# A change to a kernel

A Trainium2 kernel in raw Bass for eight cores. Each change is traced through the code before it is run; then its result is given, and at the end why.

## The inputs

From the reference program:

~~~python
D_MODEL = 1024
BATCH = 1
SEQ = 2048
DEPTH = 1
CHUNK = 64
EPS = 1e-6
HG_WIDTH = D_MODEL // 2
HG_DK = 128
HG_DV = 128
HG_HEADS = HG_WIDTH // HG_DK
RW_WIDTH = D_MODEL - HG_WIDTH
RW_HEAD = 64
RW_HEADS = RW_WIDTH // RW_HEAD
RW_DECAY_LORA = 64
RW_A_LORA = 64
RW_GATE_LORA = 128
RW_GN_EPS = 64e-5
HG_COLS = 4 * HG_WIDTH
RW_COLS = 3 * RW_WIDTH + RW_DECAY_LORA + RW_A_LORA + RW_GATE_LORA
IN_COLS = HG_COLS + RW_COLS
D_FF = ((8 * D_MODEL // 3 + 255) // 256) * 256
kernel_name = 'hymba_hgrn2_rwkv7_hybrid_block'
_drawn_inputs = setup_inputs
def setup_inputs(seed: int = 0) -> dict:
    key = jax.random.key(seed)
    ks = jax.random.split(key, 24)
    f32 = jnp.float32
    nrm = lambda k, shape, s: jax.random.normal(k, shape, f32) * s
    return {
        'x': jax.random.normal(ks[0], (BATCH, SEQ, D_MODEL), f32),
        'norm1_w': 1.0 + nrm(ks[1], (DEPTH, D_MODEL), 0.05),
        'w_in': nrm(ks[2], (DEPTH, D_MODEL, IN_COLS), D_MODEL ** -0.5),
        'hg_lower_bounds': nrm(ks[3], (DEPTH + 1, HG_WIDTH), 0.1),
        'hg_norm_w': 1.0 + nrm(ks[4], (DEPTH, HG_WIDTH), 0.05),
        'rw_mix': jax.random.uniform(ks[5], (DEPTH, RW_COLS), f32),
        'rw_w0': jax.random.uniform(ks[6], (DEPTH, RW_WIDTH), f32, -5.0, -0.5),
        'rw_w2': nrm(ks[7], (DEPTH, RW_DECAY_LORA, RW_WIDTH), 0.1 * RW_DECAY_LORA ** -0.5),
        'rw_a0': nrm(ks[8], (DEPTH, RW_WIDTH), 0.5),
        'rw_a2': nrm(ks[9], (DEPTH, RW_A_LORA, RW_WIDTH), 0.5 * RW_A_LORA ** -0.5),
        'rw_g2': nrm(ks[10], (DEPTH, RW_GATE_LORA, RW_WIDTH), RW_GATE_LORA ** -0.5),
        'rw_k_k': 0.85 + nrm(ks[11], (DEPTH, RW_WIDTH), 0.05),
        'rw_k_a': 1.0 + nrm(ks[12], (DEPTH, RW_WIDTH), 0.05),
        'rw_r_k': nrm(ks[13], (DEPTH, RW_HEADS, RW_HEAD), 0.1),
        'rw_ln_w': 1.0 + nrm(ks[14], (DEPTH, RW_WIDTH), 0.05),
        'rw_ln_b': nrm(ks[15], (DEPTH, RW_WIDTH), 0.02),
        'w_out': nrm(ks[16], (DEPTH, D_MODEL, D_MODEL), D_MODEL ** -0.5),
        'norm2_w': 1.0 + nrm(ks[17], (DEPTH, D_MODEL), 0.05),
        'ffn_w1': nrm(ks[18], (DEPTH, D_MODEL, D_FF), D_MODEL ** -0.5),
        'ffn_w3': nrm(ks[19], (DEPTH, D_MODEL, D_FF), D_MODEL ** -0.5),
        'ffn_w2': nrm(ks[20], (DEPTH, D_FF, D_MODEL), D_FF ** -0.5),
        'final_norm_w': 1.0 + nrm(ks[21], (D_MODEL,), 0.05),
    }
def setup_inputs(seed=0):
    import zlib
    import numpy as np
    out = dict(_drawn_inputs(seed))
    spreads = {}
    factors = {'hg_lower_bounds': 8.0,
     'hg_norm_w': 2.844,
     'rw_w2': 8.0,
     'rw_k_k': 3.921,
     'rw_k_a': 2.761,
     'rw_ln_w': 3.086,
     'rw_ln_b': 7.759,
     'norm2_w': 2.686}
    for name, (base, spread) in spreads.items():
        noise = np.random.default_rng([zlib.crc32(name.encode()), seed]).standard_normal(out[name].shape)
        drawn = base * np.exp(spread * noise) if base else spread * noise
        out[name] = __import__('jax').numpy.asarray(drawn.astype(out[name].dtype))
    for name, factor in factors.items():
        out[name] = (out[name] * factor).astype(out[name].dtype)
    return out
~~~

## The kernel

This version passes the check below. Parts that the changes do not touch are left out, as marked.

~~~python
from contextlib import ExitStack
import concourse.bass as bass
from concourse import mybir
F32 = mybir.dt.float32
F32R = mybir.dt.float32r
I32 = mybir.dt.int32
ALU = mybir.AluOpType
ACT = mybir.ActivationFunctionType
AX = mybir.AxisListType
CORES = 8
P = 128
CHUNK = 64
BLOCK = 512
# ... lines 14 to 22 left out
class Stages:
    def __init__(self, sem, names, ahead=0):
        self.sem, self.names, self.ahead, self.next = sem, names.split(), ahead, 0
    def at(self, step, name):
        return (step + self.ahead) * len(self.names) + self.names.index(name) + 1
    def one(self, name):
        assert self.names[self.next] == name, (self.names[self.next], name)
        self.next = (self.next + 1) % len(self.names)
        return 1
# ... lines 32 to 34 left out
def split_hi(eng, hi, raw):
    return eng.activation(hi, raw, ACT.Copy)
def split_lo(eng, lo, raw, hi):
    return eng.tensor_tensor(lo, raw, hi.bitcast(F32), ALU.subtract)
# ... lines 39 to 44 left out
def preparation(nc, ctx, dims, consts, A):
    W, COL = dims["W"], dims["COL"]
    U = W // P
# ... lines 48 to 86 left out
    def vector_part(dve):
        dve.wait_ge(loaded, 16 * len(tables))
        made_step(dve, dve.tensor_scalar(cols("omm", 14), cols("mix", 14), -1.0, 1.0, ALU.mult, ALU.add))
        made_step(dve, dve.tensor_scalar(cols("omka"), cols("k_a"), -1.0, 1.0, ALU.mult, ALU.add))
# ... lines 91 to 95 left out
    def bounds_part(dve):
        dve.wait_ge(made_act, 1)
        made_step(dve, dve.tensor_tensor(cols("low1"), cols("low0"), cols("low1"), ALU.add))
        made_step(dve, dve.reciprocal(cols("low1"), cols("low1")))
        made_step(dve, dve.tensor_tensor(cols("lb"), cols("low0"), cols("low1"), ALU.mult))
        made_step(dve, dve.tensor_scalar(cols("oml"), cols("lb"), -1.0, 1.0, ALU.mult, ALU.add))
# ... lines 102 to 148 left out
def recur(nc, dims, consts, A, S, channels, rows):
    D, T, W, OWN, COL = dims["D"], dims["T"], dims["W"], dims["OWN"], dims["COL"]
# ... lines 151 to 159 left out
    UNITS = U = W // P
    H = W // 64
    RW0 = 4 * W
    LORA0 = RW0 + 3 * W
    LAST = NB - 1
    OWN0 = BLOCK - OWN
    SLOTS = 2
# ... lines 167 to 172 left out
    w_in = A["w_in"]
# ... lines 174 to 177 left out
    for b in range(NB):
        tile_used(b, "dwda", 0, LORA0)
        for p in range(UNITS):
            for kind, first in (("k", RW0 + W), ("v", RW0 + 2 * W), ("f", W), ("i", 2 * W)):
# ... lines 182 to 184 left out
    for p in range(UNITS):
        for kind, first in (("r", RW0), ("q", 0), ("g", 3 * W)):
# ... lines 187 to 192 left out
    def project_slots(s):
        b, p = s // UNITS, s % UNITS
        if s < STEPS:
            norm = "n0 d0 n1 d1 n2 d2 n3 d3 " if p == 0 else ""
            return ("first " + norm + "k0 k1 k2 k3 v0 v1 v2 v3 f0 f1 f2 f3 i0 i1 i2 i3").split()
# ... lines 198 to 219 left out
    with ExitStack() as ctx:
        def sb(name, shape, dt=F32):
            return ctx.enter_context(nc.sbuf_tensor("r_" + name, shape, dt))
        def sem(name):
            return ctx.enter_context(nc.semaphore("r_" + name))
        hT = rows.split
        raw = [rows.raw[:, i].rearrange("p (k c) -> p k c", k=KT) for i in range(SLOTS)]
        wt = [[sb(f"w_hi{i}", [P, KT, P], F32R), sb(f"w_lo{i}", [P, KT, P], F32R)] for i in range(SLOTS)]
# ... lines 228 to 235 stand in the diff
        m_own = sb("m_own", [P, OWN + 2])
        t = {k: sb("t_" + k, [P, BLOCK]) for k in "k e1 e2 cs dm dx qq ln kk kp ak".split()}
        to = {k: sb("own_" + k, [P, OWN]) for k in "r e s".split()}
# ... lines 239 to 244 stand in the diff
        bk_ch, v_ch, hg_ch = sb("bk_ch", [P, U, 2, P]), sb("v_ch", [P, U, P]), sb("hg_ch", [P, U, 2, P])
        bk = [sb(f"bk{i}", [P, 2, W]) for i in range(2)]
        uv = [sb(f"uv{i}", [P, 2, U, 2, 64]) for i in range(2)]
        sc = [sb(f"sc{i}", [P, 2, U, 64]) for i in range(2)]
        pf = [sb(f"pf{i}", [P, H, 64]) for i in range(2)]
        at = sb("at", [P, H, 64])
# ... lines 251 to 261 left out
        def was(buf, inner):
            return buf[:, :].rearrange(f"p (a b) -> p a b", b=inner)
        rho = [was(t["k"], P), was(t["e1"], P)]
        rk_ch = was(t["e2"], P)
# ... lines 266 to 272 stand in the diff
        oh = xt[:, :, :].rearrange("p (t k) c -> p t (k c)", k=D // BLOCK)
        bank = [ctx.enter_context(nc.psum_tensor(f"r_bank{i}", [P, 512], F32)) for i in range(8)]
        b4 = [b[:, :].rearrange("p (a b) -> p a b", a=4) for b in bank]
        b8 = [b[:, :].rearrange("p (a b) -> p a b", a=8) for b in bank]
        bp = [b[:, :].rearrange("p (a b c) -> p a b c", a=4, b=2) for b in bank]
        RU, NS, HK, RY, HO = 2, 3, 4, 5, 6
        SMALL = bank[7]
        ybank = [b8[g][:, 0:4] for g in range(2)]
        zbank = [b8[g][:, 4:8] for g in range(2)]
        half = [slice(g * U, (g + 1) * U) for g in range(2)]
        ROWS = [slice(0, 64), slice(64, 128)]
# ... lines 284 to 289 stand in the diff
        NADD = Stages(sem("norm_adds"), "a1 a2 a3 a", ahead=1)
# ... lines 291 to 298 stand in the diff
        RDVE = Stages(sem("rw_dve"), "k w1 cs dm dx a1 v mx kk alpha kappa beta", ahead=1)
        RPOOL = Stages(sem("rw_pool"), "ck cv sk sv t kp ak", ahead=1)
        HACT = Stages(sem("hg_act"), "ef nf sf lf qq ee dd i", ahead=1)
        HDVE = Stages(sem("hg_dve"), "f1 kf cs dm kt", ahead=1)
        GACT, GATE = Stages(sem("own_gate_act"), "mixg expg"), Stages(sem("own_gate_dve"), "pg g1 sdg")
        FACT, FPOOL = Stages(sem("own_factor_act"), "pp qq"), Stages(sem("own_factor_pool"), "kp")
# ... lines 305 to 320 left out
        BDVE = Stages(sem("b_dve"), "a0 m0 ha0 a1 m1 ha1", ahead=2)
# ... lines 322 to 347 left out
        (load_tables, make_constants, make_tables, make_bounds, make_exponentials), constants, tables_made = \
            preparation(nc, ctx, dims, consts, A)
        block = ctx.enter_context(nc.Block())
        @block.sync
        def _(sp):
            ahead = [0]
            def load_x(b):
                sp.wait_ge(NHI.sem, NHI.at(b - 1, "hi3"))
                sp.wait_ge(NLO.sem, NLO.at(b - 1, "lo3"))
                x_t = A["x_t"][:, b * BLOCK:(b + 1) * BLOCK].rearrange("(k p) t -> p k t", p=P)
# ... lines 358 to 386 left out
            def prefetch_slot(n, name):
                if name == "turn" and FIRST - 1 <= n < NT:
                    sp.wait_ge(WLO.sem, WLO.at(NW - 1, "w"))
                    rows.load(sp, A["w_out"], n - FIRST + 1, rows.raw)
            def project_slot(s, name):
# ... lines 392 to 396 left out
                if name == "k2" and p == 0 and b < LAST:
# ... lines 398 to 412 left out
            def load_a(n):
# ... lines 414 to 418 left out
                sp.dma_start(bk_ch[ROWS[1], :, :, :], rw[ROWS[1], :, 2:4]).then_inc(ldA, 16)
                for k in range(2):
                    sp.dma_start(bk_ch[ROWS[0], :, :, ROWS[1 - k]], rw[ROWS[0], :, 2:4, ROWS[k]]).then_inc(ldA, 16)
                sp.dma_start(v_ch[:, :, :], rw[:, :, 4]).then_inc(ldA, 16)
                if is_own(n):
# ... lines 424 to 429 left out
                    if n == FIRST:
                        sp.dma_start(g2[:, :], A["rw_g2"]).then_inc(loaded_o, 16)
                        for dst, src in ((lnw, A["rw_ln_w"]), (lnb, A["rw_ln_b"])):
# ... lines 433 to 446 left out
                if name == ("z32" if last_of_block or n + 2 == FIRST else "r1") and n + 2 < NT:
                    load_a(n + 2)
                if name == "n1" and 0 <= n + 1 < NT:
                    load_h(n + 1)
# ... lines 451 to 458 stand in the diff
                    if n >= -2 and n + 2 != FIRST:
                        mix_slot(n, name)
                    for q in ps:
                        project_slot(n + LEAD, q)
# ... lines 463 to 466 left out
        def _(pe):
            begin(pe, [NPE, RPE, APE, *GPE, BPE, OBPE])
            def mm(out, lhs, rhs, start=True, stop=True):
                return pe.matmul(out, lhs, rhs, start=start, stop=stop, skip_group_check=True)
            def A_turn(n):
# ... lines 472 to 474 left out
                for b, src, name in ((0, v_ch, "v"), (1, bk_ch[:, :, 0], "bk0")):
                    pe.wait_ge(GDVE[b].sem, GDVE[b].at(n - 1, "pfin"))
                    for u in range(U):
                        last = pe.transpose(b4[b][:, u], src[:, u], ident[:, :])
                    last.then_inc(APE.sem, APE.one(name))
            def A_turn1(n):
# ... lines 481 to 483 left out
                for u in range(U):
                    last = pe.transpose(b4[0][:, u], bk_ch[:, u, 1], ident[:, :])
                last.then_inc(APE.sem, APE.one("bk1"))
            def A_bonus(n):
                pe.wait_ge(AACT.sem, AACT.at(n, "bk0"))
                for u in range(U):
                    last = mm(bank[1][:, 2 * u:2 * u + 2], rk_ch[:, u], headsel[:, :])
                last.then_inc(OAPE.sem, OAPE.one("bonus"))
            def A_scores(n, s, c):
# ... lines 493 to 501 left out
                for u in range(U):
                    for par in range(2):
                        rows = slice(64 * par, 64 * par + 64)
                        for r in ROWS:
                            held = b4[0 if r == rows else 1]
                            last = mm(held[r, u, 0:64], bk_ch[rows, u, c, r], al[s][rows, u, t])
                            if is_own(n):
                                last = mm(held[r, u, 64:128], bk_ch[rows, u, c, r], rho[s][rows, u, t])
                last.then_inc(APE.sem, APE.one(f"sc{c}"))
            def A_y(n, l):
                i = LEVELS.index(l)
                pe.wait_ge(APOOL.sem, APOOL.at(n, f"b{l}"))
                for g in range(2):
# ... lines 515 to 518 left out
                    for u in range(U):
                        for r in ROWS:
                            last = mm(ybank[g][r, u], bl[(i + 1) % 2][r, g * U + u], ts[r, g * U + u])
                    last.then_inc(GPE[g].sem, GPE[g].one(f"y{l}"))
            def A_z(n, l):
                for g in range(2):
# ... lines 525 to 534 left out
                    for u in range(U):
                        for r in ROWS:
                            last = mm(zbank[g][r, u], turned[r, g * U + u], other[r, g * U + u])
                    last.then_inc(GPE[g].sem, GPE[g].one(f"z{l}"))
            def B_r(n, s, c):
# ... lines 540 to 547 left out
                for u in range(U):
                    for par in range(2):
                        mm(b8[RU][ROWS[1 - par], u], sc[s][ROWS[par], c, u], uv[s][ROWS[par], c, u, par], start=(u == 0), stop=False)
                pe.wait_ge(BDVE.sem, BDVE.at(n - 1 + c, f"m{1 - c}"))
                for u in range(U):
                    for par in range(2):
                        last = mm(b8[RU][ROWS[1 - par], u], al[s][ROWS[par], u, t], nst[ROWS[par], u], start=False)
                last.then_inc(BPE.sem, BPE.one(f"r{c}"))
                if is_own(n):
# ... lines 557 to 559 left out
                    for u in range(U):
                        for par in range(2):
                            mm(b8[RY][ROWS[1 - par], c * U + u], sc_own[s][ROWS[par], c, U + u], uv[s][ROWS[par], c, u, par],
                               start=(u == 0), stop=False)
                            last = mm(b8[RY][ROWS[1 - par], c * U + u], rho[s][ROWS[par], u, t], nst[ROWS[par], u],
                                      start=False, stop=False)
                    last.then_inc(OBPE.sem, OBPE.one(f"q{c}"))
            def B_u(n, s, c):
# ... lines 568 to 570 left out
                for u in range(U):
                    for r in ROWS:
                        last = mm(b8[RU][r, U + u], pf[s][r, c * U + u], rneg[r, c * U + u])
                last.then_inc(BPE.sem, BPE.one(f"u{c}"))
            def B_n(n, s, c):
# ... lines 576 to 580 left out
                for u in range(U):
                    for par in range(2):
                        last = mm(b8[NS][ROWS[par], u], bk[s][:, c, u * P + 64 * par:u * P + 64 * par + 64], uv[s][:, c, u, par])
                last.then_inc(BPE.sem, BPE.one(f"n{c}"))
            def B_y(n, s, c):
                for u in range(U):
                    for par in range(2):
                        last = mm(b8[RY][ROWS[1 - par], c * U + u], sc_own[s][ROWS[1 - par], c, u], uv[s][ROWS[1 - par], c, u, par],
                                  start=False)
                last.then_inc(OBPE.sem, OBPE.one(f"y{c}"))
            def H_scores(n):
                pe.wait_ge(OBDVE.sem, OBDVE.at(o(n) - 1, "on"))
                for u in range(U):
                    last = mm(b4[HO][:, u], hg_ch[:, u, 0], hg_own[:, u, 0])
                last.then_inc(OBPE.sem, OBPE.one("hs"))
            def H_turn(src, b, s, name):
                for u in range(U):
                    last = pe.transpose(b4[b][:, u], src[:, u], ident[:, :])
                last.then_inc(s.sem, s.one(name))
            def H_o(n):
# ... lines 601 to 603 left out
                for u in range(U):
                    last = mm(b4[HO][:, u], hsc[:, u], itok[:, u], start=(u == 0), stop=False)
                last.then_inc(OBPE.sem, OBPE.one("ho"))
            def H_u(n, c):
# ... lines 608 to 612 left out
                for u in range(U):
                    last = mm(b4[HK][:, u], ktok[rows, u], itok[rows, u])
                last.then_inc(BPE.sem, BPE.one(f"hu{c}"))
            def H_q(n, c):
                pe.wait_ge(BPOOL.sem, BPOOL.at(n - 1 + c, f"hm{1 - c}"))
                for u in range(U):
                    last = mm(b4[HO][64 * c:64 * c + 64, u], hg_own[:, u, 0, 64 * c:64 * c + 64], hst[:, u], start=False)
                last.then_inc(OBPE.sem, OBPE.one(f"o{c}"))
            def keep_warm(count):
                for _ in range(count):
                    mm(SMALL[:, 0:P], ones[:, :], ident[:, :])
            def bank_free(w):
# ... lines 625 to 627 left out
                if kind == "dwda":
                    pe.wait_ge(LDVE.sem, LDVE.at(b, "pa"))
# ... lines 630 to 643 left out
            def product(b, kind, u, part, parts, first=0):
# ... lines 645 to 652 left out
                for k in range(KT * part // parts, KT * (part + 1) // parts):
                    last = three_passes(pe, prod(w)[:, first:BLOCK], (wt[w % SLOTS][0][:, k], wt[w % SLOTS][1][:, k]),
                                        (hT[0][:, k, first:BLOCK], hT[1][:, k, first:BLOCK]), k == 0, k == KT - 1)
                if part == parts - 1:
                    last.then_inc(PROD.sem, PROD.one("w"))
            def norm_sums(b):
# ... lines 659 to 661 left out
                pe.matmul(SMALL[:, :], ones[:, :], sums[:, 0], start=True, stop=True).then_inc(NPE.sem, NPE.one("sum"))
            def project_slot(s, name):
                if s >= STEPS:
                    if name in own_names[:NW - W0]:
                        kind, p = (name, 0) if name == "dg" else (name[0], int(name[1]))
                        product(LAST, kind, p, 0, 1, OWN0 - 2 if kind in ("dg", "r") else OWN0)
                    return
                b, p = s // UNITS, s % UNITS
# ... lines 670 to 684 stand in the diff
                if name == "f0":
                    pe.wait_ge(RACT.sem, RACT.at(s, "ea"))
                    pe.wait_ge(RACT.sem, RACT.at(s, "sq"))
                    pe.matmul(SMALL[:, :], headsum[:, :], t["kk"][:, :], start=True, stop=True).then_inc(RPE.sem, RPE.one("ss"))
                if name[0] in "kvfi" and name != "first":
                    product(b, name[0], p, int(name[1]), 4)
            def mix_slot(n, name):
# ... lines 692 to 745 left out
                elif name == "y4" and full:
                    pe.wait_ge(loaded_o, 48)
                    pe.wait_ge(BACT.sem, BACT.at(n, "U11"))
                    mm(bank[RU][:, :], sdg, g2[:, :]).then_inc(OBPE.sem, OBPE.one("gate"))
                elif name == "z4" and full:
# ... lines 751 to 757 stand in the diff
                    if n >= -1:
                        mix_slot(n, name)
                    for q in ps:
                        project_slot(n + LEAD, q)
        @block.scalar
        def _(act):
            begin(act, [rows.HI, NHI, LACT, RACT, HACT, XACT, YACT, AACT, *GACTS, BACT, OBACT])
            act.preload_act_table_set(ONE_SET)
            ahead = [0]
            def copy(dst, src, s, name, scale=1.0):
                act.activation(dst, src, ACT.Copy, scale=scale).then_inc(s.sem, s.one(name))
# ... lines 769 to 776 left out
            def weights_up_to(w):
                while ahead[0] <= w:
# ... lines 779 to 782 left out
                    split_hi(act, wt[w_ % SLOTS][0][:, :, :], raw[w_ % SLOTS][:, :, :]).then_inc(WHI.sem, WHI.one("w"))
# ... lines 784 to 787 left out
                act.activation(e, e, ACT.Ln, bias=column(prm, COL["one"])).then_inc(s.sem, s.one(ln))
                act.wait_ge(s.sem, s.at(n, ln))
                exp(dst, e, s, stage, -1.0)
            def shifted(dst, src, mixcol, s, stage):
                act.activation(dst, src, ACT.Copy, scale=column(prm, mixcol)).then_inc(s.sem, s.one(stage))
# ... lines 793 to 800 left out
            def root(b):
                act.wait_ge(NPE.sem, NPE.at(b, "sum"))
                act.wait_ge(NSC.sem, NSC.at(b - 1, "x3"))
                act.activation(rstds[:, :], SMALL[:, :], ACT.Ln, scale=1.0 / D, bias=column(prm, COL["eps"]))\
# ... lines 805 to 807 left out
            def hi(b, j):
# ... lines 809 to 811 left out
                split_hi(act, hT[0][:, 2 * j:2 * j + 2, :], xt[:, 2 * j:2 * j + 2]).then_inc(NHI.sem, NHI.one(f"hi{j}"))
            def chunk_decays(unit, b, scale, s):
                at_ = slice(unit * NC + b * BC, unit * NC + (b + 1) * BC)
                exp(keepE[:, at_], t["cs"][:, CHUNK // 2::CHUNK], s, "ee", scale)
                exp(keepL[:, at_], t["dm"][:, CHUNK - 1::CHUNK], s, "dd", scale)
            def inputs(s):
# ... lines 818 to 822 left out
                act.activation(out["i"][:, :], prod(w)[:, :], ACT.Copy).then_inc(HACT.sem, HACT.one("i"))
# ... lines 824 to 849 left out
            def project_slot(s, name):
# ... lines 851 to 865 left out
                elif name == "k0" and p == 0:
# ... lines 867 to 870 left out
                    act.wait_ge(RPOOL.sem, RPOOL.at(s - 1, "sk"))
                    shifted(m["k"][:, 1:BLOCK + 1], prod(where[b, "dwda", 0])[:, :], COL["mix"] + 3 * UNITS, LACT, "mixa")
                elif name == "k1" and p == 0:
                    act.wait_ge(LDVE.sem, LDVE.at(b, "pa"))
# ... lines 875 to 881 stand in the diff
                    act.wait_ge(PROD.sem, PROD.at(where[b, "k", p], "w"))
                    act.wait_ge(RDVE.sem, RDVE.at(s - 1, "k"))
                    act.wait_ge(LDVE.sem, LDVE.at(b, "pa"))
                    act.wait_ge(RPOOL.sem, RPOOL.at(s - 1, "sk"))
                    act.wait_ge(LPOOL.sem, LPOOL.at(b, "sa"))
                    shifted(m["k"][:, 1:BLOCK + 1], prod(where[b, "k", p])[:, :], COL["mix"] + UNITS + p, RACT, "mk")
                elif name == "v1":
                    act.wait_ge(RPE.sem, RPE.at(s, "w"))
                    act.wait_ge(HDVE.sem, HDVE.at(s - 1, "kf"))
                    act.wait_ge(LDVE.sem, LDVE.at(b, "rec"))
                    exp(t["e1"][:, :], SMALL[:, :], RACT, "ew", -1.0, column(prm, COL["nw0"] + p))
                elif name == "v2":
# ... lines 894 to 896 left out
                    act.wait_ge(RPOOL.sem, RPOOL.at(s - 1, "ak"))
# ... lines 898 to 900 left out
                elif name == "v3":
                    act.wait_ge(RPE.sem, RPE.at(s, "a"))
                    act.wait_ge(RPOOL.sem, RPOOL.at(s - 1, "ak"))
                    exp(t["e2"][:, :], SMALL[:, :], RACT, "ea", -1.0, column(prm, COL["na0"] + p))
# ... lines 905 to 910 left out
                elif name == "f1":
                    act.wait_ge(RDVE.sem, RDVE.at(s, "a1"))
# ... lines 913 to 916 left out
                    exp(t["qq"][:, :], t["dm"][:, :], RACT, "qq", DECAY)
                    exp(t["dx"][:, :], t["dx"][:, :], RACT, "px", -DECAY)
                    if own:
                        act.wait_ge(NLO.sem, NLO.at(LAST, "lo3"))
                        exp(own_pp[:, p], t["dm"][:, OWN0:BLOCK], FACT, "pp", -DECAY)
# ... lines 922 to 943 left out
                elif name == "i3":
                    act.wait_ge(HDVE.sem, HDVE.at(s, "dm"))
                    act.wait_ge(RDVE.sem, RDVE.at(s, "beta"))
                    exp(t["qq"][:, :], t["dm"][:, :], HACT, "qq", -1.0)
                    chunk_decays(UNITS + p, b, 1.0, HACT)
                    if own:
                        exp(own_qq[:, p], t["dm"][:, OWN0:BLOCK], FACT, "qq", 1.0)
                weights_up_to(split_at(s, name))
            def mix_slot(n, name):
                s, t_, m_ = n % 2, (n + 1) % 2, n + 1
                ahead, now, full = m_ < NT, n >= 0, is_own(n)
                if ahead:
                    if name == "turn":
# ... lines 957 to 960 left out
                        for c in range(2):
                            for par in range(2):
                                copy(uv[t_][ROWS[par], c, :, par], bp[0][ROWS[c], :, par], AACT, f"v{c}{par}")
# ... lines 964 to 986 left out
                elif name == "u0":
                    act.wait_ge(BPE.sem, BPE.at(n, "u0"))
                    for par in range(2):
                        copy(uv[s][ROWS[1 - par], 0, :, par], b8[RU][ROWS[1 - par], U:2 * U], BACT, f"U0{par}")
# ... lines 991 to 1000 left out
                elif name == "u1":
                    act.wait_ge(BPE.sem, BPE.at(n, "u1"))
                    for par in range(2):
                        copy(uv[s][ROWS[1 - par], 1, :, par], b8[RU][ROWS[1 - par], U:2 * U], BACT, f"U1{par}")
                if not full:
                    return
                if name == "n1":
                    act.wait_ge(OBPE.sem, OBPE.at(o(n), "y1"))
                    for par in range(2):
                        act.activation(ry[ROWS[0], :, par], b8[RY][ROWS[1 - par], 0:U], ACT.Copy)
                    act.activation(ry[ROWS[1], :, 0], b8[RY][ROWS[1], U:2 * U], ACT.Copy)
                    copy(ry[ROWS[1], :, 1], b8[RY][ROWS[0], U:2 * U], OBACT, "ysb")
# ... lines 1013 to 1044 left out
        def _(dve):
# ... lines 1046 to 1068 left out
            def state(n, c):
# ... lines 1070 to 1072 left out
                tt(nst[:, :, :], nst[:, :, :], b8[NS][:, 0:U], ALU.add, BDVE, f"a{c}")
# ... lines 1074 to 1077 left out
            def add_h(n, c):
# ... lines 1079 to 1082 left out
                tt(hst[:, :, :], hst[:, :, :], b4[HK], ALU.add, BDVE, f"ha{c}")
            def total(dst, src, name):
                dve.tensor_reduce(dst, src, AX.X, ALU.add).then_inc(OBDVE.sem, OBDVE.one(name))
# ... lines 1086 to 1088 left out
            def weights_up_to(w):
                while ahead[0] <= w:
                    w_ = ahead[0]
                    dve.wait_ge(WHI.sem, WHI.at(w_, "w"))
                    split_lo(dve, wt[w_ % SLOTS][1][:, :, :], raw[w_ % SLOTS][:, :, :], wt[w_ % SLOTS][0][:, :, :])\
                        .then_inc(WLO.sem, WLO.one("w"))
                    ahead[0] += 1
            def unshift(dst, src, c, mm_, s, stage):
                dve.scalar_tensor_tensor(out=dst, in0=src, scalar=column(prm, COL["omm"] + c), in1=mm_,
                                         op0=ALU.mult, op1=ALU.add).then_inc(s.sem, s.one(stage))
            def one_plus(e, s, stage):
                dve.tensor_scalar(e, e, 1.0, None, ALU.add).then_inc(s.sem, s.one(stage))
# ... lines 1101 to 1108 left out
            def relative(s, n):
                cs = t["cs"][:, :].rearrange("p (c t) -> p c t", t=CHUNK)
                dve.wait_ge(s.sem, s.at(n, "cs"))
                dve.tensor_tensor(t["dm"][:, :].rearrange("p (c t) -> p c t", t=CHUNK), cs,
                                  cs[:, :, CHUNK // 2:CHUNK // 2 + 1].broadcast_to([P, BC, CHUNK]), ALU.subtract)\
                   .then_inc(s.sem, s.one("dm"))
            def scale(b, j):
                dve.wait_ge(NSQ.sem, NSQ.at(b, "rstd"))
                for k in (2 * j, 2 * j + 1):
                    last = dve.scalar_tensor_tensor(out=xt[:, k], in0=xt[:, k], scalar=column(prm, COL["nw1"] + k),
                                                    in1=rstds[:, :], op0=ALU.mult, op1=ALU.mult)
                last.then_inc(NSC.sem, NSC.one(f"x{j}"))
            def lo(b, j):
                dve.wait_ge(NHI.sem, NHI.at(b, f"hi{j}"))
                split_lo(dve, hT[1][:, 2 * j:2 * j + 2, :], xt[:, 2 * j:2 * j + 2], hT[0][:, 2 * j:2 * j + 2, :])\
# ... lines 1124 to 1140 left out
            def own_ended(w):
# ... lines 1142 to 1145 left out
                if kind == "r":
                    dve.wait_ge(XDVE.sem, XDVE.at(p, "r"))
                    dve.wait_ge(FACT.sem, FACT.at(UNITS - 1, "qq"))
                    dve.wait_ge(FPOOL.sem, FPOOL.at(UNITS - 1, "kp"))
# ... lines 1150 to 1161 left out
            def project_slot(s, name):
# ... lines 1163 to 1182 left out
                elif name == "k0" and p == 0:
                    dve.wait_ge(LACT.sem, LACT.at(b, "mixa"))
                    dve.wait_ge(LPOOL.sem, LPOOL.at(b, "ca"))
                    dve.wait_ge(RPOOL.sem, RPOOL.at(s - 1, "kp"))
                    unshift(t["k"][:, :], prod(where[b, "dwda", 0])[:, :], 3 * UNITS, m["k"][:, 0:BLOCK], LDVE, "pa")
                elif name == "k1" and p == 0:
                    dve.wait_ge(LACT.sem, LACT.at(b, "expa"))
                    one_plus(t["e1"][0:64, :], LDVE, "a1")
                    dve.wait_ge(LDVE.sem, LDVE.at(b, "a1"))
# ... lines 1192 to 1205 stand in the diff
                    cap(t["e1"][:, :], RDVE, "w1")
                elif name == "v3":
                    dve.wait_ge(RACT.sem, RACT.at(s, "sg"))
                    dve.wait_ge(HACT.sem, HACT.at(s - 1, "ee"))
                    dve.tensor_tensor_scan(t["cs"][:, :], resets[:, :], t["e1"][:, :], 0.0, ALU.mult, ALU.add)\
                       .then_inc(RDVE.sem, RDVE.one("cs"))
# ... lines 1212 to 1215 left out
                    dve.wait_ge(RDVE.sem, RDVE.at(s, "dm"))
                    dve.tensor_tensor(t["dx"][:, :], t["dm"][:, :], t["e1"][:, :], ALU.subtract).then_inc(RDVE.sem, RDVE.one("dx"))
                elif name == "f0":
                    dve.wait_ge(RACT.sem, RACT.at(s, "ea"))
                    cap(t["e2"][:, :], RDVE, "a1")
                elif name == "f1":
# ... lines 1222 to 1226 left out
                    dve.wait_ge(RPE.sem, RPE.at(s, "ss"))
                    dve.tensor_scalar(t["ln"][:, :], SMALL[:, :], KK_GUARD, None, ALU.max).then_inc(RDVE.sem, RDVE.one("mx"))
                elif name == "f3":
# ... lines 1230 to 1235 left out
                    dve.wait_ge(RPOOL.sem, RPOOL.at(s, "kp"))
                    key(1, t["kp"], "kappa")
                elif name == "i0":
                    dve.wait_ge(HACT.sem, HACT.at(s, "ef"))
                    cap(t["e1"][:, :], HDVE, "f1")
                    dve.wait_ge(RPOOL.sem, RPOOL.at(s, "ak"))
                    key(0, t["ak"], "beta")
                elif name == "i2":
# ... lines 1244 to 1246 left out
                    dve.tensor_scalar(out["kt"][:, :], t["e1"][:, :], column(prm, COL["noml"] + p), column(prm, COL["oml"] + p),
                                      ALU.mult, ALU.add).then_inc(HDVE.sem, HDVE.one("kf"))
                    dve.wait_ge(HACT.sem, HACT.at(s, "lf"))
                    dve.wait_ge(RACT.sem, RACT.at(s, "ee"))
                    dve.tensor_tensor_scan(t["cs"][:, :], resets[:, :], t["dx"][:, :], 0.0, ALU.mult, ALU.add)\
                       .then_inc(HDVE.sem, HDVE.one("cs"))
# ... lines 1253 to 1260 left out
            def mix_slot(n, name):
                s, t_, m_ = n % 2, (n + 1) % 2, n + 1
                ahead, now, full = m_ < NT, n >= 0, is_own(n)
                if ahead:
# ... lines 1265 to 1280 left out
                    elif name == "sc1":
# ... lines 1282 to 1287 left out
                        tt(pst[:, :, :], pst[:, :, :], eye[:, :].unsqueeze(1).broadcast_to([P, H, 64]), ALU.add, ADVE, "Pi")
# ... lines 1289 to 1320 left out
                elif name == "y4":
# ... lines 1322 to 1324 left out
                    dve.scalar_tensor_tensor(out=ry8, in0=ystat.unsqueeze(2).broadcast_to([P, H, 64]), scalar=-1.0 / 64,
                                             in1=ry8, op0=ALU.mult, op1=ALU.add).then_inc(OBDVE.sem, OBDVE.one("ymu"))
# ... lines 1327 to 1335 left out
                elif name == "z16":
                    flat = ry[:, :, :, :].rearrange("p a b c -> p (a b c)")
                    dve.wait_ge(OBDVE.sem, OBDVE.at(o(n), "yn"))
                    tt(flat, flat, lnw[:, :], ALU.mult, OBDVE, "yw")
                    dve.wait_ge(OBDVE.sem, OBDVE.at(o(n), "yw"))
                    dve.wait_ge(OAPOOL.sem, OAPOOL.at(o(n), "bv"))
                    tt(ry[:, :, :, :], ry[:, :, :, :], bv[s], ALU.add, OBDVE, "yb")
                elif name == "y32":
                    dve.wait_ge(OBDVE.sem, OBDVE.at(o(n), "yb"))
                    dve.wait_ge(OBPE.sem, OBPE.at(o(n), "gate"))
                    tt(oh[:, o(n), W:D].rearrange("p (a b) -> p a b", a=H), b8[RU], ry8, ALU.mult, OBDVE, "gy")
                    dve.wait_ge(OBACT.sem, OBACT.at(o(n), "oe"))
                    tt(oh[:, o(n), 0:W].rearrange("p (a b) -> p a b", a=U), b4[HO], orstd.unsqueeze(2).broadcast_to([P, U, P]),
# ... lines 1349 to 1372 left out
        def _(pool):
# ... lines 1374 to 1416 left out
            def project_slot(s, name):
# ... lines 1418 to 1429 left out
                elif name == "k1":
                    pool.wait_ge(RDVE.sem, RDVE.at(s - 1, "k"))
                    pool.wait_ge(LDVE.sem, LDVE.at(b, "pa"))
# ... lines 1433 to 1441 left out
                elif name == "f2":
# ... lines 1443 to 1445 left out
                    if s > step(LAST, 0):
                        pool.wait_ge(FPOOL.sem, FPOOL.at(p - 1, "kp"))
                    pool.wait_ge(*tables_made)
                    pool.tensor_scalar(t["kp"][:, :], t["e2"][:, :], column(prm, COL["k_a"] + p), column(prm, COL["omka"] + p),
                                       ALU.mult, ALU.add).then_inc(RPOOL.sem, RPOOL.one("t"))
                    pool.wait_ge(RPOOL.sem, RPOOL.at(s, "t"))
                    pool.tensor_tensor(t["kp"][:, :], t["k"][:, :], t["kp"][:, :], ALU.mult).then_inc(RPOOL.sem, RPOOL.one("kp"))
                elif name == "f3":
                    if b == LAST:
                        pool.wait_ge(RPOOL.sem, RPOOL.at(s, "kp"))
                        pool.wait_ge(NLO.sem, NLO.at(LAST, "lo3"))
                        pool.tensor_scalar(own_kp[:, p], t["kp"][:, OWN0:BLOCK], column(prm, COL["r_k"] + p), None, ALU.mult)\
                            .then_inc(FPOOL.sem, FPOOL.one("kp"))
                    pool.wait_ge(RDVE.sem, RDVE.at(s, "kk"))
                    pool.wait_ge(RDVE.sem, RDVE.at(s - 1, "beta"))
                    pool.tensor_tensor(t["ak"][:, :], t["kk"][:, :], t["e2"][:, :], ALU.mult).then_inc(RPOOL.sem, RPOOL.one("ak"))
# ... lines 1462 to 1505 left out
class Rows:
    G = 256
    EARLY = 3
    def __init__(self, nc, ctx, D):
        self.D, self.GT = D, self.G // P
        self.raw = ctx.enter_context(nc.sbuf_tensor("rows_raw", [P, self.GT, D], F32))
# ... lines 1512 to 1520 left out
        before = q - 1 if q < self.EARLY else q - 2
# ... lines 1522 to 1526 left out
    def split_hi(self, eng, q, raw):
        count = sum(self.slot(i) == self.slot(q) for i in range(q + 1))
        eng.wait_ge(self.loaded[self.slot(q)], 16 * count)
        split_hi(eng, self.place[q % 2][0], raw[:, :, :]).then_inc(self.HI.sem, self.HI.one("dn"))
    def split_lo(self, eng, q, raw):
        eng.wait_ge(self.HI.sem, self.HI.at(q, "dn"))
        split_lo(eng, self.place[q % 2][1], raw[:, :, :], self.place[q % 2][0]).then_inc(self.LO.sem, self.LO.one("dn"))
def feed(nc, dims, consts, A, own, rows, out):
    D, DF, OT, COL = dims["D"], dims["F"], dims["OWN"] // P, dims["COL"]
    KT = D // P
    G = rows.G
    GROUPS = DF // G
# ... lines 1539 to 1542 left out
    OUTS = KT // GT
    ROWS = OUTS + GROUPS
    with ExitStack() as ctx:
        def sb(name, shape, dt=F32):
            return ctx.enter_context(nc.sbuf_tensor("f_" + name, shape, dt))
        def sem(name):
            return ctx.enter_context(nc.semaphore("f_" + name))
# ... lines 1550 to 1561 left out
        bank = [ctx.enter_context(nc.psum_tensor(f"f_bank{i}", [P, BLOCK], F32)) for i in range(8)]
# ... lines 1563 to 1580 left out
        def _(sp):
# ... lines 1582 to 1593 left out
            sp.dma_start(x[:, :, :], A["x"].rearrange("(t p) d -> p t d", p=P)).then_inc(loaded_x, 16)
            sp.dma_start(norm2_row, A["norm2_w"].partition_broadcast(P)).then_inc(loaded_n, 16)
            sp.dma_start(norm_row, A["final_norm_w"].partition_broadcast(P)).then_inc(loaded_n, 16)
# ... lines 1597 to 1674 left out
        def _(act):
            begin(act, [WHI, SACT, HACT])
            act.preload_act_table_set(ONE_SET)
            def split_up(g):
                act.wait_ge(loaded_up[g % RAW], (g // RAW + 1) * 32)
                act.wait_ge(UPE.sem, UPE.at(g - 2, "u1"))
                split_hi(act, up[g % 2][0][:, :, :, :], up_raw[g % RAW][:, :, :, :]).then_inc(WHI.sem, WHI.one("up"))
# ... lines 1682 to 1730 left out
        def _(dve):
# ... lines 1732 to 1784 left out
            for i in range(OT):
                dve.wait_ge(DPE.sem, DPE.at(ROWS - 1, f"d{i}"))
# ... lines 1787 to 1791 left out
def hymba(nc, A, out):
    D, T = A["x_t"].shape
    OWN = T // CORES
    W = D // 2
    U = W // P
# ... lines 1797 to 1804 left out
    A = dict(A)
    A["x"] = A["x"][0]
    for name in ("w_in", "rw_w2", "rw_a2", "rw_g2", "w_out", "ffn_w1", "ffn_w3", "ffn_w2"):
        A[name] = A[name][0]
    S = {
        "rw": nc.dram_tensor("s_rw", (NT, P, U * 6, P), F32).ap(),
        "hg": nc.dram_tensor("s_hg", (NT, P, U * 4, P), F32).ap(),
        "sdg": nc.dram_tensor("s_sdg", (OWN // P, P, 1, P), F32).ap(),
    }
    with ExitStack() as ctx:
        def sb(name, shape, dt=F32):
            return ctx.enter_context(nc.sbuf_tensor(name, shape, dt))
# ... lines 1817 to 1826 left out
def kernel(**inputs):
# ... lines 1828 to 1832 left out
    _, T, D = x.shape
# ... lines 1834 to 1852 left out
~~~

## The check

Each version is built for the chip and then run in the instruction-level simulator with its race detector on. The run must end, and the outputs must be finite and agree with the reference within bounds. A version can fail by a data race, a semaphore race, a deadlock, NaN or inf, wrong values, a read of memory that it has not written, or a refusal by the build. The simulator fills memory that was never written with NaN and refuses most reads of bytes that still belong to an earlier tile.

## Change 1, to the kernel above

~~~diff
--- before.py
+++ after.py
@@ -228,8 +228,8 @@
         xt = channels
         sums, squares = sb("sums", [P, 2, BLOCK]), sb("squares", [P, 2, BLOCK])
         rstds = sb("rstds", [P, BLOCK])
-        lora2 = sb("lora2", [P, W])
-        tda = sb("tda", [P, BLOCK])
+        w2hi, a2hi, lora2 = (sb(k, [P, W], F32R) for k in ("w2_hi", "a2_hi", "lora2"))
+        xw, xa = sb("xw", [P, BLOCK], F32R), sb("xa", [P, BLOCK], F32R)
         resets = sb("resets", [P, BLOCK])
         carry = sb("carry", [P, 16])
         m = {k: sb("m_" + k, [P, BLOCK + 1]) for k in "kv"}
@@ -239,6 +239,7 @@
         out = {k: sb("out_" + k, [P, BLOCK]) for k in ("al", "v", "kt", "i")}
         out_own = {k: sb("out_own_" + k, [P, OWN]) for k in ("rh", "rk")}
         out_bk = sb("out_bk", [P, BC, 2, CHUNK])
+        lora_raw = t["kp"]
         keepE, keepL = sb("keep_E", [P, 2 * U * NC]), sb("keep_L", [P, 2 * U * NC])
         own_pp, own_kp, own_qq = (xt[:, 2 * i:2 * i + 2].rearrange("p k (u t) -> p (k u) t", t=OWN) for i in range(3))
         al = [sb(f"al{i}", [P, U, P]) for i in range(2)]
@@ -266,7 +267,7 @@
         hg_own = sums[:, :, :].rearrange("p k (a t) -> p (k a) t", t=P).rearrange("p (u k) t -> p u k t", k=2)
         sc_own = [out_bk[:, :, :, :].rearrange("p (c h) k t -> p c (h k) t", c=2),
                   squares[:, :, :].rearrange("p c (h t) -> p c h t", h=H)]
-        g2, lnw, lnb = lora2, t["cs"], t["dm"]
+        g2, lnw, lnb = t["ak"], t["cs"], t["dm"]
         sdg = resets[:, 0:P]
         bv = [t[k][:, :].rearrange("p (u h t) -> p u h t", u=U, h=2) for k in ("dx", "qq")]
         hsc, gtok, sq = was(t["ln"], P), was(t["kk"], P), t["kp"][:, :]
@@ -284,6 +285,7 @@
         def prod(w):
             return bank[5 + w % 2]
         loaded_c, loaded_o, ready, masks_made = sem("loaded_consts"), sem("loaded_own_consts"), sem("ready"), sem("masks_made")
+        lora_hi, lora_lo = sem("lora_hi"), sem("lora_lo")
         loaded_x = [sem(f"loaded_x{i}") for i in range(PAIRS)]
         loaded_w = [sem(f"loaded_w{i}") for i in range(SLOTS)]
         NSQ = Stages(sem("norm_squares"), "s0 s1 s2 s3 ln rstd")
@@ -291,8 +293,8 @@
         NPE, NSC = Stages(sem("norm_sums"), "sum", ahead=1), Stages(sem("norm_scale"), "x0 x1 x2 x3", ahead=1)
         NHI, NLO = Stages(sem("norm_hi"), "hi0 hi1 hi2 hi3", ahead=1), Stages(sem("norm_lo"), "lo0 lo1 lo2 lo3", ahead=1)
         WHI, WLO, PROD = Stages(sem("split_hi"), "w"), Stages(sem("split_lo"), "w"), Stages(sem("product"), "w")
-        LACT = Stages(sem("lora_act"), "mixa expa copya", ahead=1)
-        LDVE = Stages(sem("lora_dve"), "pa a1 rec tanh", ahead=1)
+        LACT = Stages(sem("lora_act"), "mixa expa copya hiw", ahead=1)
+        LDVE = Stages(sem("lora_dve"), "pa a1 rec tanh loa low", ahead=1)
         LPOOL = Stages(sem("lora_pool"), "ca sa", ahead=1)
         RPE = Stages(sem("rw_pe"), "w a ss", ahead=1)
         RACT = Stages(sem("rw_act"), "mk ew lw sg sq ea mv la a qq px ln inv ee dd", ahead=1)
@@ -451,8 +453,8 @@
             load_x(0)
             loads_up_to(SLOTS - 1)
             load_tables(sp)
-            sp.dma_start(lora2[0:64, :], A["rw_w2"]).then_inc(loaded_c, 16)
-            sp.dma_start(lora2[64:128, :], A["rw_a2"]).then_inc(loaded_c, 16)
+            sp.dma_start(lora_raw[0:64, :], A["rw_w2"]).then_inc(loaded_c, 16)
+            sp.dma_start(lora_raw[64:128, :], A["rw_a2"]).then_inc(loaded_c, 16)
             loads_up_to(2 * SLOTS - 1)
             for n in range(-LEAD, NT):
                 for name, ps in slots(n):
@@ -670,15 +672,17 @@
                 if name[0] == "d":
                     product(b, "dwda", 0, int(name[1]), 4)
                 if name == "v0":
-                    pe.wait_ge(LACT.sem, LACT.at(b, "copya"))
-                    pe.wait_ge(LDVE.sem, LDVE.at(b, "tanh"))
+                    pe.wait_ge(lora_lo, 2)
+                    pe.wait_ge(LDVE.sem, LDVE.at(b, "low"))
                     pe.wait_ge(RDVE.sem, RDVE.at(s - 1, "mx"))
                     pe.wait_ge(NSQ.sem, NSQ.at(b, "ln"))
-                    pe.matmul(SMALL[:, :], lora2[0:64, p * P:(p + 1) * P], tda[0:64, :], start=True, stop=True)\
+                    pe.matmul(SMALL[:, :], w2hi[:, p * P:(p + 1) * P], xw[:, :], start=True, stop=False)
+                    pe.matmul(SMALL[:, :], lora2[0:64, p * P:(p + 1) * P], xw[0:64, :], start=False, stop=True)\
                       .then_inc(RPE.sem, RPE.one("w"))
                 if name == "v2":
                     pe.wait_ge(RACT.sem, RACT.at(s, "ew"))
-                    pe.matmul(SMALL[:, :], lora2[64:128, p * P:(p + 1) * P], tda[64:128, :], start=True, stop=True)\
+                    pe.matmul(SMALL[:, :], a2hi[:, p * P:(p + 1) * P], xa[:, :], start=True, stop=False)
+                    pe.matmul(SMALL[:, :], lora2[64:128, p * P:(p + 1) * P], xa[64:128, :], start=False, stop=True)\
                       .then_inc(RPE.sem, RPE.one("a"))
                 if name == "f2" and p == UNITS - 1 and b < LAST:
                     norm_sums(b + 1)
@@ -751,7 +755,6 @@
                     H_q(n, 1)
             pe.wait_ge(*constants)
             norm_sums(0)
-            pe.wait_ge(loaded_c, 32)
             pe.wait_ge(zeroed, ZEROED)
             for n in range(-LEAD, NT):
                 for name, ps in slots(n):
@@ -875,7 +878,17 @@
                     act.wait_ge(HDVE.sem, HDVE.at(s - 1, "kf"))
                     exp(t["e1"][0:64, :], t["k"][0:64, :], LACT, "expa", -2.0)
                     act.wait_ge(RPE.sem, RPE.at(s - 1, "a"))
-                    act.activation(tda[64:128, :], t["k"][64:128, :], ACT.Copy).then_inc(LACT.sem, LACT.one("copya"))
+                    split_hi(act, xa[64:128, :], t["k"][64:128, :]).then_inc(LACT.sem, LACT.one("copya"))
+                    if b == 0:
+                        act.wait_ge(loaded_c, 32)
+                        for r in ROWS:
+                            split_hi(act, w2hi[r, :], lora_raw[0:64, :])
+                        for r in ROWS:
+                            last = split_hi(act, a2hi[r, :], lora_raw[64:128, :])
+                        last.then_inc(lora_hi, 1)
+                elif name == "k2" and p == 0:
+                    act.wait_ge(LDVE.sem, LDVE.at(b, "tanh"))
+                    split_hi(act, xw[0:64, :], t["cs"][0:64, :]).then_inc(LACT.sem, LACT.one("hiw"))
                 elif name == "k1" and 0 < p < PAIRS and b < LAST:
                     squared(b + 1, p)
                 elif name == "v0":
@@ -1192,14 +1205,22 @@
                     dve.wait_ge(HACT.sem, HACT.at(s - 1, "ee"))
                     dve.reciprocal(t["cs"][0:64, :], t["e1"][0:64, :]).then_inc(LDVE.sem, LDVE.one("rec"))
                     dve.wait_ge(LDVE.sem, LDVE.at(b, "rec"))
-                    dve.wait_ge(RPE.sem, RPE.at(s - 1, "w"))
-                    dve.tensor_scalar(tda[0:64, :], t["cs"][0:64, :], 2.0, -1.0, ALU.mult, ALU.add)\
+                    dve.tensor_scalar(t["cs"][0:64, :], t["cs"][0:64, :], 2.0, -1.0, ALU.mult, ALU.add)\
                        .then_inc(LDVE.sem, LDVE.one("tanh"))
+                elif name == "k2" and p == 0:
+                    if b == 0:
+                        dve.wait_ge(lora_hi, 1)
+                        split_lo(dve, lora2[0:64, :], lora_raw[0:64, :], w2hi[0:64, :]).then_inc(lora_lo, 1)
+                        split_lo(dve, lora2[64:128, :], lora_raw[64:128, :], a2hi[64:128, :]).then_inc(lora_lo, 1)
+                    dve.wait_ge(LACT.sem, LACT.at(b, "copya"))
+                    split_lo(dve, xa[0:64, :], t["k"][64:128, :], xa[64:128, :]).then_inc(LDVE.sem, LDVE.one("loa"))
+                    dve.wait_ge(LACT.sem, LACT.at(b, "hiw"))
+                    split_lo(dve, xw[64:128, :], t["cs"][0:64, :], xw[0:64, :]).then_inc(LDVE.sem, LDVE.one("low"))
                 elif name == "v0":
                     dve.wait_ge(RACT.sem, RACT.at(s, "mk"))
                     dve.wait_ge(RPOOL.sem, RPOOL.at(s, "ck"))
                     dve.wait_ge(RPOOL.sem, RPOOL.at(s - 1, "kp"))
-                    dve.wait_ge(LACT.sem, LACT.at(b, "copya"))
+                    dve.wait_ge(LDVE.sem, LDVE.at(b, "low"))
                     unshift(t["k"][:, :], prod(where[b, "k", p])[:, :], UNITS + p, m["k"][:, 0:BLOCK], RDVE, "k")
                 elif name == "v1":
                     dve.wait_ge(RACT.sem, RACT.at(s, "ew"))
~~~

### Trace

1. The hunks in order.
- Buffers: `tda` goes. `w2hi`, `a2hi`, `lora2` become [128, 512] F32R, and `xw`, `xa` are new [128, 512] F32R tiles.
- `lora_raw` is `t["kp"]`, and `g2` moves from `lora2` to `t["ak"]`.
- Semaphores: `lora_hi` and `lora_lo` are new. `LACT` gains `hiw`; `LDVE` gains `loa low`.
- SP: the two weight DMAs go to `lora_raw` and still add 32 to `loaded_c`.
- PE: v0 and v2 become two matmuls each into `SMALL` (bank 7), with new waits. The startup wait `loaded_c, 32` goes.
- ACT: splits at k1, and a new k2 branch.
- DVE: tanh is written in place in `t["cs"]`, the wait on RPE "w" goes, a k2 branch is added, and v0 waits on `low`.

2. Algebra. For w, rows 0:64 of `xw` hold hi and rows 64:128 hold lo. `w2hi` holds the same 64 rows twice, because `for r in ROWS` copies `lora_raw[0:64, :]` to both halves. The K=128 product gives Whi·xhi + Whi·xlo. The K=64 product adds `lora2[0:64]`·`xw[0:64]`, which is Wlo·xhi. For a, `xa[64:128]` is hi and `xa[0:64]` is lo. `a2hi` is doubled from `lora_raw[64:128]`, and the correction uses rows 64:128 on both sides. Only lo·lo is dropped, so values stay close.

3. Stage order. `one` asserts the sequence. ACT issues mixa (k0), expa and copya (k1), hiw (k2). DVE issues pa (k0), a1, rec, tanh (k1), loa, low (k2). Both match the new strings, and `at` scales with `len(self.names)`. The new branches are keyed on p == 0, once per block, like the others. Whether an unseen earlier ACT or DVE branch already catches "k2" is in left-out lines; the printed chain has none.

4. Raw weights, first trip. Does anything read `lora_raw` before the DMAs land? ACT at s = 0, k1 runs `act.wait_ge(loaded_c, 32)`, the full count of both DMAs, before four copies. The last copy increments `lora_hi`. ScalarE is a strict FIFO, and the passing `ry` copies use the same form, with only the last one signalling. DVE waits `lora_hi, 1` before its two subtractions, each adding 1 to `lora_lo`. PE waits for 2 before v0, which also covers the removed startup wait. The copies are guarded by `b == 0`, so the levels 1 and 2 are each reached once and never shared.

5. Can Pool overwrite `t["kp"]` too early? Its first printed write is at f2, `pool.tensor_scalar(t["kp"], t["e2"], ...)`. The f2 waits are left out, but the read operand `e2` is made by `exp(t["e2"], SMALL, RACT, "ea")`, which waits RPE "a". That matmul follows PE's wait on `lora_lo`, 2. A wait that orders the read of finished `e2` therefore also orders the write after all readers of the raw weights.

6. Reuse of `xa` and `xw` across blocks. Take block 1, s = 4, k1: ACT waits `RPE.at(3, "a")` before writing `xa[64:128]`. The "a" increment is on the second matmul of v2, and matmuls complete in program order, so every read of `xa` and `xw` in block 0 is over. ACT's later write of `xw[0:64]` follows it on the queue. DVE writes `xa[0:64]` after `copya` of this block, and `xw[64:128]` after `hiw`; both carry the same order. At s = 0, `RPE.at(-1, "a")` is met by the ahead credit. The dropped wait on RPE "w" protected only `tda`, and tanh now writes `cs`.

7. `t["cs"]` and `t["k"]`. `rec` still waits HACT "ee" of s - 1, and tanh waits `rec`. ACT reads `cs` after tanh. DVE reads it after `hiw`. The next writer is the DVE scan at v3, behind DVE's own wait on `hiw`, so ACT's read is done. For `t["k"]`, `loa` waits `copya`, which waited on `pa`. The unshift at v0 waits `LDVE.at(b, "low")`, past both the ACT copy and the DVE subtraction. No gap is left.

8. Does PE have everything at v0 and v2? `low` follows `loa` (which waited `copya`) and `hiw`, so all four halves of `xw` and `xa` are written. The weights are behind `lora_lo`. All 128 rows of each K=128 operand have a writer, so nothing unwritten is read.

9. PSUM. `SMALL` is entered after RDVE "mx" of s - 1 and NSQ "ln", as before. v2 still waits RACT "ew" before overwriting. `start=True, stop=False` then `start=False, stop=True` cover the same [128, 512] output, exactly one bank, so the second adds on set bits. Could the K=128 and K=64 pair count as two row tiles colliding in one bank? The Trainium skill's PSUM page measures that error for different row tiles of one tiling mode. Here the second tile lies inside the rows of the first, in another mode, so the measured case is not this one; a residual doubt remains.

10. Operand rules. The `split_lo` inputs start together: 0 and 0 for w2 and `xw`, 64 and 64 for a2 and `xa`. Only outputs change halves, so the VectorE differing-quadrant hazard does not arise. Both matmul operands are F32R and are produced as F32R by ACT or DVE, as for `wt`. `hi.bitcast(F32)` acts on partition slices of plain tiles.

11. Deadlock. At k2 DVE waits for ACT's `hiw`; ACT's `hiw` waits for DVE's tanh from k1. ACT's k1 waits only on the DMA, older RPE and DVE's `pa`. PE's v0 waits on k2 work. A possible return edge is `weights_up_to` at k1, whose waits for freed slots are left out. Splitting f while k is current would need PROD of k, which PE gives at k3, ahead of v0. No cycle appears.

12. `g2 = t["ak"]`. Its DMA is in `load_a(FIRST)`, behind loads of `rw` for the first own chunk. Those rows include beta for every unit of the last block, and `key(0, t["ak"], "beta")` is the last printed reader of `ak`. Loading valid rows needs beta finished; the waits themselves are left out. No printed alias of the mixing phase uses `ak`: `k e1 e2 cs dm dx qq ln kk kp` are taken. Shape [128, 512] F32 fits the gate matmul with F32 `sdg`.

13. Space. The growth is four new 2 KiB tiles less `tda`, 6 KiB per partition. Several allocations are left out, so the total cannot be formed; a refusal is possible but not shown.

14. Weighing. No certain fault is met. The riskiest new access is the raw weights living in `t["kp"]`, closed by `pe.wait_ge(lora_lo, 2)` ahead of the chain that produces `e2`. Unseen space use and the mixed row-tile pair are the remaining doubts. The forecast is a pass.

Verdict before the run: it passes the check (chance of passing: 80 in 100).

### Result

The version passed the check. It also gave the right result on a Trainium2 chip.

## Why change 1 passed

A near version failed with a data race:

~~~text
RaceCondition: Single-core race (core 0)
WRITE(r_t_k) without proper synchronization with prior op READ(r_t_k) which is DVE instruction #38, but this WRITE is only synchronized with DVE instructions through #35.
Prior Instruction I-11361 : DVE TensorTensor wait:S[r_lora_act]>=7 out=[dt.float32r@r_xa_set:[[512, 64], [1, 512]]] in=[dt.float32@r_t_k_set+32768:[[512, 64], [1, 512]], dt.float32@r_xa_set+32768:[[512, 64], [1, 512]]] op=AluOpType.subtract  update:S[r_lora_dve]++1
[cut]
~~~

From that version to this one:

~~~diff
--- before.py
+++ after.py
@@ -1221,5 +1221,5 @@
                     dve.wait_ge(RPOOL.sem, RPOOL.at(s, "ck"))
                     dve.wait_ge(RPOOL.sem, RPOOL.at(s - 1, "kp"))
-                    dve.wait_ge(LACT.sem, LACT.at(b, "copya"))
+                    dve.wait_ge(LDVE.sem, LDVE.at(b, "low"))
                     unshift(t["k"][:, :], prod(where[b, "k", p])[:, :], UNITS + p, m["k"][:, 0:BLOCK], RDVE, "k")
                 elif name == "v1":
~~~

The easiest place to break is the reuse of `t["k"]` at v0. The change adds a reader of it on VectorE: `split_lo(dve, xa[0:64, :], t["k"][64:128, :], xa[64:128, :])` at k2. Soon after, on the same engine, `unshift(t["k"][:, :], ...)` overwrites the tile. Before the change the printed readers between `pa` and that overwrite were both on ScalarE, `expa` and then `copya`, counted in that order on one stage semaphore, so a wait on `copya` was enough.

`dve.wait_ge(LDVE.sem, LDVE.at(b, "low"))` now precedes the overwrite. `low` is counted after `loa` on one stage semaphore, so it covers that read, and also the `copya` and `hiw` waits made earlier on the queue.

The near version kept the `copya` wait. Its message names the reader: a DVE subtract into `r_xa` from `r_t_k` rows 64 to 127, waiting `S[r_lora_act]>=7`, which is `LACT.at(0, "copya")` = 1·4 + 2 + 1. The unsynchronized WRITE is the v0 `unshift`: the one line that differs between the two versions is the wait ahead of it, and it is the next printed write of `t["k"]` after that read. It was ordered only through DVE #35, while the read is #38.

The deciding rule is the checker's, from the message: VectorE queue order does not order a write after an earlier VectorE read. The Trainium skill measures only same-engine read-after-write as unsafe. The near version on a chip: not run.

The trace in hindsight. The forecast was right. Step 7 decided it: it named ScalarE's copy and VectorE's subtraction as readers of `t["k"]` and closed them with `LDVE.at(b, "low")`. Step 11 has one false sentence: ACT's k1 does not wait only on the DMA, older RPE and `pa`, since a context line of the diff there also waits `HDVE.at(s - 1, "kf")`. That count comes from the step before, earlier on DVE's queue than `tanh`, so it closes no cycle and the conclusion stands.

Step 7 tested the later scan into `t["cs"]` only against ScalarE's read; VectorE's own read in `low` is covered by the same v0 wait.

Steps 5, 11, 12 and 13 rested partly on left-out lines. The pass settles the space question of 13 and, for the simulator, the orderings in 5, 11 and 12. Step 9's doubt about a K=128 and a K=64 matmul in one bank is answered for this kernel by the correct chip result, not as a general rule.

To carry over. When a change adds a second reader of a reused tile on the engine that later overwrites it, check that the overwrite waits on a count reached after that new read, not only on the older reader's count.
